# Trunk layer: gMLP, LRU and SSD mixers, gated merge, MLP, norms

A Trainium2 kernel in Tile, and a series of changes to it. Each change is traced through the code, then its result is given.

The kernel RMS-normalizes 1024 rows of `x`, transposes them on the TensorEngine, and keeps the operands of its projections as a high and a low float32r part, so that each 128-deep step of a projection is three matmuls accumulated in a PSUM tile. Column blocks of `w_in` form a queue of units; `run()` prefetches weights, issues a unit's product, calls its `post`, and advances the generators in `pending`, which carry the multi-stage SSD, LRU and gMLP work on the Tensor, Vector, Scalar and GpSimd engines. Branch results and gates go to DRAM scratch. After `mixers.close()` the pools `act2` and `act3` serve the three branch products, the output projection, the residual `H`, and an MLP whose `up` units alternate with `down` passes. Waits follow from the accesses to tiles and scratch tensors, and each pool tag hands out its slots in the order of first writes.

## The inputs

The reference program's inputs, by name, type and shape:

~~~text
x: float32 [1, 1024, 1024]
norm_mix_g: float32 [1, 1024]
w_in: float32 [1, 1024, 10256]
b_gate: float32 [1, 3, 1024]
gmlp_ln_g: float32 [1, 1024]
gmlp_ln_b: float32 [1, 1024]
gmlp_w_s: float32 [1, 8, 128, 128]
gmlp_b_s: float32 [1, 8, 128]
lru_conv_w: float32 [1, 4, 1024]
lru_conv_b: float32 [1, 1024]
lru_w_r: float32 [1, 8, 128, 128]
lru_b_r: float32 [1, 1024]
lru_w_i: float32 [1, 8, 128, 128]
lru_b_i: float32 [1, 1024]
lru_lambda: float32 [1, 1024]
ssd_conv_w: float32 [1, 4, 2048]
ssd_conv_b: float32 [1, 2048]
ssd_dt_bias: float32 [1, 16]
ssd_a_log: float32 [1, 16]
ssd_d: float32 [1, 16]
ssd_norm_g: float32 [1, 1024]
w_branch_a: float32 [1, 1024, 1024]
w_branch_b: float32 [1, 1024, 1024]
w_branch_c: float32 [1, 1024, 1024]
w_out: float32 [1, 1024, 1024]
norm_mlp_g: float32 [1, 1024]
w_mlp_up: float32 [1, 1024, 4096]
w_mlp_down: float32 [1, 4096, 1024]
final_norm_g: float32 [1024]
~~~

## The kernel

This version passes the check below.

~~~python
from contextlib import ExitStack
import concourse.bass as bass
import concourse.tile as tile
from concourse import mybir
from concourse._compat import with_exitstack
from concourse.masks import make_identity
F32 = mybir.dt.float32
F32R = mybir.dt.float32r
I32 = mybir.dt.int32
AF = mybir.ActivationFunctionType
ALU = mybir.AluOpType
P = 128
T = 1024
D = 1024
KD = D // P
NCH = T // P
HF = 512
EPS = 1e-6
GELU_C = 0.044715
GELU_S = 0.7978845608028654
C_U, C_V, C_XB, C_GATE, C_Z, C_XBC, C_DT, C_G = 0, 1024, 2048, 3072, 4096, 5120, 7168, 7184
VBLOCKS = ((678, 346, True), (0, 340, False), (340, 338, False))
AHEAD = 2
@with_exitstack
def trunk_kernel(ctx: ExitStack, tc: tile.TileContext, x, norm_mix_g, w_in, b_gate, gmlp_ln_g, gmlp_ln_b,
                 gmlp_w_s, gmlp_b_s, lru_conv_w, lru_conv_b, lru_w_r, lru_b_r, lru_w_i, lru_b_i, lru_lambda,
                 ssd_conv_w, ssd_conv_b, ssd_dt_bias, ssd_a_log, ssd_d, ssd_norm_g,
                 w_branch_a, w_branch_b, w_branch_c, w_out, norm_mlp_g, w_mlp_up, w_mlp_down,
                 final_norm_g, out):
    nc = tc.nc
    x, w_in, b_gate, out = x[0], w_in[0], b_gate[0], out[0]
    w_out, w_up, w_dn = w_out[0], w_mlp_up[0], w_mlp_down[0]
    base = ctx.enter_context(tc.tile_pool(name="base", bufs=1))
    wp = ctx.enter_context(tc.tile_pool(name="w", bufs=6))
    rawp = ctx.enter_context(tc.tile_pool(name="raw", bufs=2))
    small = ctx.enter_context(tc.tile_pool(name="small", bufs=1))
    mainp = ctx.enter_context(tc.tile_pool(name="mainps", bufs=2, space=bass.MemoryType.PSUM))
    auxp = ctx.enter_context(tc.tile_pool(name="auxps", bufs=4, space=bass.MemoryType.PSUM))
    dram = ctx.enter_context(tc.tile_pool(name="scratch", bufs=1, space=bass.MemoryType.DRAM))
    normed = ExitStack()
    xp = normed.enter_context(tc.tile_pool(name="xn", bufs=16, side="right"))
    mixers = ExitStack()
    halfp = mixers.enter_context(tc.tile_pool(name="half", bufs=16))
    pools = [mixers.enter_context(tc.tile_pool(name="act", bufs=16))]
    lrup = mixers.enter_context(tc.tile_pool(name="lruw", bufs=1))
    const = mixers.enter_context(tc.tile_pool(name="const", bufs=1))
    uid = [0]
    def nm(s):
        uid[0] += 1
        return f"{s}_{uid[0]}"
    def act(shape=(P, T), dt=F32):
        return pools[0].tile(list(shape), dt, tag="act", name=nm("a"))
    def half_(shape=(P, HF), dt=F32):
        return halfp.tile(list(shape), dt, tag="half", name=nm("h"))
    def aux():
        return auxp.tile([P, HF], F32, tag="aux", name=nm("aux"))
    def sm(n, tag, dt=F32, bufs=None):
        return small.tile([P, n], dt, tag=tag, name=nm(tag), bufs=bufs)
    tt = nc.vector.tensor_tensor
    stt = nc.vector.scalar_tensor_tensor
    ts = nc.vector.tensor_scalar
    actv = nc.scalar.activation
    mm = nc.tensor.matmul
    def hsl(h):
        return slice(h * HF, h * HF + HF)
    g_row = act()
    rows = []
    for c in range(4):
        t = act()
        nc.sync.dma_start(out=t, in_=x[c * P:(c + 1) * P, :])
        if c == 0:
            nc.scalar.dma_start(out=g_row, in_=norm_mix_g[0].partition_broadcast(P))
        rows.append(t)
    ident = base.tile([P, P], F32, name="ident")
    make_identity(nc, ident)
    ones = const.tile([P, P], F32, name="ones")
    nc.vector.memset(ones, 1.0)
    tri = const.tile([P, P], F32, name="tri")
    nc.gpsimd.affine_select(out=tri, in_=ones, pattern=[[1, P]], compare_op=ALU.is_ge, fill=0.0,
                            base=0, channel_multiplier=-1)
    neg = const.tile([P, P], F32, name="neg")
    ts(out=neg, in0=tri, scalar1=-1.0, scalar2=3.0e38, op0=ALU.add, op1=ALU.mult)
    eps4 = base.tile([P, 1], F32, name="eps4")
    nc.vector.memset(eps4, 4.0 * EPS)
    def rsqrt_col(dst, v, scale, e):
        ve, r, q = sm(1, "rsq_v", bufs=2), sm(1, "rsq_r", bufs=2), sm(1, "rsq_q", bufs=2)
        ts(out=ve, in0=v, scalar1=scale, scalar2=e, op0=ALU.mult, op1=ALU.add)
        ts(out=r.bitcast(I32), in0=ve.bitcast(I32), scalar1=1, scalar2=None, op0=ALU.arith_shift_right)
        ts(out=r.bitcast(I32), in0=r.bitcast(I32), scalar1=-1.0, scalar2=float(0x5F3759DF), op0=ALU.mult, op1=ALU.add)
        for i in range(3):
            stt(out=q, in0=r, scalar=ve, in1=r, op0=ALU.mult, op1=ALU.mult)
            ts(out=q, in0=q, scalar1=-0.5, scalar2=1.5, op0=ALU.mult, op1=ALU.add)
            tt(out=(dst if i == 2 else r), in0=r, in1=q, op=ALU.mult)
    def row_rms(row, junk):
        ssum = sm(1, "ssum", bufs=2)
        actv(junk, row, AF.Square, accum_out=ssum)
        rs = sm(1, "rs", bufs=2)
        rsqrt_col(rs, ssum, 1.0 / D, EPS)
        return rs
    def split(dst_hi, dst_lo, src, eng=None):
        actv(dst_hi, src, AF.Copy)
        (eng or nc.vector).tensor_tensor(out=dst_lo, in0=src, in1=dst_hi.bitcast(F32), op=ALU.subtract)
    class Pairs:
        def __init__(self, *new):
            self.t, self.new = {}, new
        def tile(self, part, half, kp):
            if (part, half, kp) not in self.t:
                self.t[part, half, kp] = self.new[half % len(self.new)]((P, 4, 2, P), F32R)
            return self.t[part, half, kp]
        def rhs(self, part, k, half):
            return self.tile(part, half, k // 2)[:, :, k % 2, :]
        def tok(self, part, k, c):
            return self.tile(part, c // 4, k // 2)[:, c % 4, k % 2, :]
    class Whole:
        def __init__(self, hi, lo):
            self.p = (hi, lo)
        def rhs(self, part, k, half):
            return self.p[part][k][:, hsl(half)]
    def norm_rows(row, g):
        xn = act()
        rs = row_rms(row, xn)
        stt(out=xn, in0=row, scalar=rs, in1=g, op0=ALU.mult, op1=ALU.mult)
        return xn
    def transpose_rows(xn, c, dst):
        for q in range(2):
            ps = aux()
            for i in range(4):
                k = q * 4 + i
                nc.tensor.transpose(out=ps[:, i * P:(i + 1) * P], in_=xn[:, k * P:(k + 1) * P], identity=ident)
            for kp in range(2):
                pv = ps[:, kp * 256:kp * 256 + 256].rearrange("p (k l) -> p k l", k=2)
                h_ = dst.tile(0, c // 4, q * 2 + kp)[:, c % 4]
                actv(h_, pv, AF.Copy)
                tt(out=dst.tile(1, c // 4, q * 2 + kp)[:, c % 4], in0=pv, in1=h_.bitcast(F32), op=ALU.subtract)
    def w_pair(in_w):
        if not in_w:
            return act((P, 2, HF), F32R), act((P, 2, HF), F32R)
        return [wp.tile([P, 2, HF], F32R, tag="w", name=nm("wb")) for _ in range(2)]
    def v_weights(bi):
        c0, n, has_dt = VBLOCKS[bi]
        nt = n + (16 if has_dt else 0)
        out_ = []
        for k2 in range(4):
            raw = rawp.tile([P, 2, HF], F32, tag="raw", name=nm("raw"))
            rsl = slice(k2 * 256, k2 * 256 + 256)
            nc.sync.dma_start(out=raw[:, :, :n], in_=w_in[rsl, C_V + c0:C_V + c0 + n].rearrange("(k p) e -> p k e", p=P))
            if has_dt:
                nc.sync.dma_start(out=raw[:, :, n:nt], in_=w_in[rsl, C_DT:C_DT + 16].rearrange("(k p) e -> p k e", p=P))
            if bi == 1:
                hi, lo = w_pair(k2 < 3)
                split(hi[:, :, :nt], lo[:, :, :nt], raw[:, :, :nt])
                out_ += [(hi[:, k, :nt], lo[:, k, :nt]) for k in range(2)]
            else:
                for k in range(2):
                    hi, lo = half_(dt=F32R), half_(dt=F32R)
                    split(hi[:, :nt], lo[:, :nt], raw[:, k, :nt])
                    out_.append((hi[:, :nt], lo[:, :nt]))
        return out_
    X = Pairs(lambda shape, dt_: xp.tile(list(shape), dt_, tag="xn", name=nm("xn")))
    def columns(name, parts):
        n = sum(a.shape[0] for a in parts)
        rws = const.tile([n, P], F32, name=name + "_r")
        r = 0
        for a in parts:
            nc.gpsimd.dma_start(out=rws[r:r + a.shape[0], :], in_=a)
            r += a.shape[0]
        ps = aux()
        nc.tensor.transpose(out=ps[:, :n], in_=rws[:n, :], identity=ident[:n, :n])
        cols = const.tile([P, n], F32, name=name)
        nc.vector.tensor_copy(out=cols, in_=ps[:, :n])
        return cols
    def rows_of(a):
        return a.rearrange("(n p) -> n p", p=P)
    def softplus(dst, v):
        n = v.shape[-1]
        buf = half_()
        na, z, z2, p = (buf[:, i * P:i * P + n] for i in range(4))
        stt(out=na, in0=v, scalar=-1.0, in1=v, op0=ALU.mult, op1=ALU.min)
        actv(na, na, AF.Exp)
        ts(out=z, in0=na, scalar1=2.0, scalar2=None, op0=ALU.add)
        nc.vector.reciprocal(out=z, in_=z)
        tt(out=z, in0=na, in1=z, op=ALU.mult)
        tt(out=z2, in0=z, in1=z, op=ALU.mult)
        ts(out=p, in0=z2, scalar1=2.0 / 17, scalar2=2.0 / 15, op0=ALU.mult, op1=ALU.add)
        for m in (13, 11, 9, 7, 5, 3, 1):
            tt(out=p, in0=p, in1=z2, op=ALU.mult)
            ts(out=p, in0=p, scalar1=2.0 / m, scalar2=None, op0=ALU.add)
        tt(out=p, in0=p, in1=z, op=ALU.mult)
        stt(out=dst, in0=v, scalar=0.0, in1=p, op0=ALU.max, op1=ALU.add)
    def gelu2(dst, ps, w):
        sq = act()[:, :w]
        actv(sq, ps, AF.Square)
        stt(out=sq, in0=sq, scalar=1.0 / GELU_C, in1=ps, op0=ALU.add, op1=ALU.mult)
        actv(sq, sq, AF.Tanh, scale=GELU_S * GELU_C)
        stt(out=dst, in0=sq, scalar=1.0, in1=ps, op0=ALU.add, op1=ALU.mult)
    dtb = const.tile([P, 16], F32, name="dtb")
    nc.gpsimd.dma_start(out=dtb, in_=ssd_dt_bias[0].partition_broadcast(P))
    al = const.tile([P, 16], F32, name="al")
    nc.gpsimd.dma_start(out=al, in_=ssd_a_log[0].partition_broadcast(P))
    dtr = const.tile([P, NCH, 16], F32, name="dtr")
    v2 = [act() for _ in range(NCH)]
    def v_chunk(bi, wk, c):
        c0, n, has_dt = VBLOCKS[bi]
        nt = n + (16 if has_dt else 0)
        ps = aux()
        i = 0
        for k in range(KD):
            for a, w in ((0, 0), (0, 1), (1, 0)):
                mm(ps[:, :nt], X.tok(a, k, c), wk[k][w], start=(i == 0), stop=(i == 3 * KD - 1))
                i += 1
        gelu2(v2[c][:, c0:c0 + n], ps[:, :n], n)
        if has_dt:
            tt(out=dtr[:, c, :], in0=ps[:, n:nt], in1=dtb, op=ALU.add)
    def v_block(bi, wk):
        for c in range(NCH):
            v_chunk(bi, wk, c)
    for c in range(NCH + 1):
        if c < NCH:
            xn = norm_rows(rows[c], g_row)
            if c == 0:
                wv0 = v_weights(0)
            if c < 4:
                t = act()
                nc.sync.dma_start(out=t, in_=x[(c + 4) * P:(c + 5) * P, :])
                rows.append(t)
            transpose_rows(xn, c, X)
        if c:
            v_chunk(0, wv0, c - 1)
    wv1 = v_weights(1)
    va = columns("va", [b_gate.rearrange("k (n p) -> (k n) p", p=P), rows_of(gmlp_ln_g[0]), rows_of(gmlp_ln_b[0]),
                        rows_of(lru_conv_b[0]), rows_of(lru_b_r[0]), rows_of(lru_b_i[0]), rows_of(lru_lambda[0]),
                        rows_of(ssd_norm_g[0]), rows_of(ssd_conv_b[0]),
                        lru_conv_w[0].rearrange("k (n p) -> (k n) p", p=P)])
    BG, LNG, LNB, LCB, LBR, LBI, LAM, SNG, SCB, LCW = 0, 24, 32, 40, 48, 56, 64, 72, 80, 96
    vb = columns("vb", [ssd_conv_w[0].rearrange("k (n p) -> (k n) p", p=P)])
    vh = base.tile([P, P], F32, name="vh")
    ts(out=vh, in0=va, scalar1=0.5, scalar2=None, op0=ALU.mult)
    scw = const.tile([P, 64], F32, name="scw")
    ts(out=scw, in0=vb, scalar1=0.5, scalar2=None, op0=ALU.mult)
    dt = const.tile([P, NCH, 16], F32, name="dt")
    softplus(dt.rearrange("p c h -> p (c h)"), dtr.rearrange("p c h -> p (c h)"))
    na = const.tile([P, 16], F32, name="na")
    actv(na, al, AF.Exp)
    nlam = const.tile([P, 8], F32, name="nlam")
    ts(out=nlam, in0=va[:, LAM:LAM + 8], scalar1=-1.0, scalar2=None, op0=ALU.mult)
    spl = const.tile([P, 8], F32, name="spl")
    softplus(spl, nlam)
    s1 = const.tile([P, 8], F32, name="s1")
    ts(out=s1, in0=spl, scalar1=-2.0, scalar2=None, op0=ALU.mult)
    s2 = const.tile([P, 8], F32, name="s2")
    ts(out=s2, in0=spl, scalar1=-4.0, scalar2=None, op0=ALU.mult)
    wv2 = v_weights(2)
    v_block(1, wv1)
    adt = const.tile([P, NCH, 16], F32, name="adt")
    ts(out=adt, in0=dt, scalar1=-1.0, scalar2=None, op0=ALU.mult)
    tt(out=adt, in0=adt, in1=na.unsqueeze(1).to_broadcast([P, NCH, 16]), op=ALU.mult)
    adt_f = adt.rearrange("p c h -> p (c h)")
    ps_a = aux()
    mm(ps_a[:, :P], tri, adt_f, start=True, stop=True)
    mm(ps_a[:, P:2 * P], ones, adt_f, start=True, stop=True)
    acs = const.tile([P, P], F32, name="acs")
    nc.vector.tensor_copy(out=acs, in_=ps_a[:, :P])
    nacs = const.tile([P, P], F32, name="nacs")
    ts(out=nacs, in0=acs, scalar1=-1.0, scalar2=None, op0=ALU.mult)
    etot = const.tile([P, P], F32, name="etot")
    actv(etot, ps_a[:, P:2 * P], AF.Exp)
    w2 = const.tile([P, NCH, 16], F32, name="w2")
    w2f = w2.rearrange("p c h -> p (c h)")
    tt(out=w2f, in0=ps_a[:, P:2 * P], in1=acs, op=ALU.subtract)
    actv(w2f, w2f, AF.Exp)
    tt(out=w2f, in0=w2f, in1=dt.rearrange("p c h -> p (c h)"), op=ALU.mult)
    acs_d = dram.tile([2, P, P], F32, name="acs_d")
    nc.tensor.transpose(out=ps_a[:, 2 * P:3 * P], in_=acs, identity=ident)
    acsT = const.tile([P, 2, P], F32, name="acsT")
    nc.vector.tensor_copy(out=acsT[:, 0, :], in_=ps_a[:, 2 * P:3 * P])
    actv(acsT[:, 1, :], ps_a[:, 2 * P:3 * P], AF.Exp)
    nc.gpsimd.dma_start(out=acs_d.rearrange("t r l -> r t l"), in_=acsT)
    acs_v = acs_d.rearrange("t (c h) l -> t c h l", h=16)
    dcol = const.tile([P, 8], F32, name="dcol")
    dv = ssd_d[0].rearrange("(t h) -> h t", h=2)
    for h in range(2):
        nc.gpsimd.dma_start(out=dcol[64 * h:64 * h + 64, :], in_=dv[h].partition_broadcast(64))
    def wtile(src, n=[0]):
        raw = rawp.tile([P, KD, P], F32, tag="raw", name=nm("raw"))
        nc.sync.dma_start(out=raw, in_=src.rearrange("(k p) e -> p k e", p=P))
        hi = wp.tile([P, KD, P], F32R, tag="w", name=nm("wh"))
        lo = wp.tile([P, KD, P], F32R, tag="w", name=nm("wl"))
        n[0] += 1
        split(hi, lo, raw, nc.gpsimd if n[0] % 3 == 0 else nc.vector)
        return hi, lo
    queue, ready, pending = [], [], []
    def unit(src, a, post):
        queue.append((src, a, post))
    def later(gen):
        pending.append(gen)
    def step():
        for g_ in list(pending):
            try:
                next(g_)
            except StopIteration:
                pending.remove(g_)
    def ahead(n):
        while len(ready) < min(n, len(queue)):
            ready.append(wtile(queue[len(ready)][0]))
    def product(ps, w, a, halves=(0, 1)):
        n = 0
        for k in range(KD):
            for wi, ai in ((0, 0), (0, 1), (1, 0)):
                for h in halves:
                    mm(ps[:, hsl(h)], w[wi][:, k, :], a.rhs(ai, k, h), start=(n == 0), stop=(n == 3 * KD - 1))
                n += 1
    def run():
        while queue:
            ahead(AHEAD + 1)
            src, a, post = queue.pop(0)
            w = ready.pop(0)
            ps = mainp.tile([P, T], F32, tag="ps", name=nm("ps"))
            product(ps, w, a)
            post(ps)
            step()
    def unit_in(col, post):
        unit(w_in[:, col:col + P], X, post)
    def conv(dst, ps, taps, bias):
        actv(dst, ps, AF.Identity, scale=taps[3], bias=bias)
        for j in (1, 2, 3):
            stt(out=dst[:, j:], in0=ps[:, :T - j], scalar=taps[3 - j], in1=dst[:, j:], op0=ALU.mult, op1=ALU.add)
    yd = {b: dram.tile([KD, P, T], F32, name=f"y{b}_d") for b in "abc"}
    gd = [dram.tile([KD, P, T], F32, name=f"g{b}_d") for b in range(3)]
    def ssd_units(g):
        S = {}
        def xbc(key, ct):
            def post(ps):
                c = act()
                conv(c, ps, [scw[:, j * 16 + ct:j * 16 + ct + 1] for j in range(4)], vh[:, SCB + ct:SCB + ct + 1])
                t = act()
                actv(t, c, AF.Tanh)
                stt(out=c, in0=t, scalar=1.0, in1=c, op0=ALU.add, op1=ALU.mult)
                S[key] = c
                if key == "x1":
                    later(ssd_stages(g, S))
            unit_in(C_XBC + ct * P, post)
        def z(j):
            def post(ps):
                t = act()
                actv(t, ps, AF.Tanh, scale=0.5)
                stt(out=t, in0=t, scalar=1.0, in1=ps, op0=ALU.add, op1=ALU.mult)
                S["z", j] = t
            unit_in(C_Z + (2 * g + j) * P, post)
        xbc("b", 8 + g)
        xbc("c", 12 + g)
        xbc("x0", 2 * g)
        xbc("x1", 2 * g + 1)
        z(0)
        z(1)
    def ssd_stages(g, S):
        Bf, Cf, Xf = S["b"], S["c"], (S["x0"], S["x1"])
        hs = slice(4 * g, 4 * g + 4)
        Bt = act((P, NCH, P))
        xdt, xw, E, cb, pv, er, sq = {}, {}, {}, {}, {}, {}, {}
        def tok(c):
            return slice(c * P, (c + 1) * P)
        def rows_in(half):
            for q in (2 * half, 2 * half + 1):
                e = E[q] = act((P, 2, 4, P))
                for cc in range(2):
                    nc.gpsimd.dma_start(out=e[:, cc], in_=acs_v[0, 2 * q + cc, hs, :].partition_broadcast(P))
        def s1_(half):
            for q in (2 * half, 2 * half + 1):
                ps = aux()
                for cc in range(2):
                    for j in range(2):
                        o = cc * 256 + j * P
                        nc.tensor.transpose(out=ps[:, o:o + P], in_=Xf[j][:, tok(2 * q + cc)], identity=ident)
                ev = ps.rearrange("p (c h d) -> p c h d", c=2, h=4)
                xdt[q], xw[q] = half_((P, 2, 4, 64)), half_((P, 2, 4, 64))
                tt(out=xdt[q], in0=ev, in1=dt[:, 2 * q:2 * q + 2, hs].unsqueeze(3).to_broadcast([P, 2, 4, 64]), op=ALU.mult)
                tt(out=xw[q], in0=ev, in1=w2[:, 2 * q:2 * q + 2, hs].unsqueeze(3).to_broadcast([P, 2, 4, 64]), op=ALU.mult)
            ps = aux()
            for i in range(4):
                nc.tensor.transpose(out=ps[:, tok(i)], in_=Bf[:, tok(half * 4 + i)], identity=ident)
            actv(Bt[:, half * 4:half * 4 + 4, :], ps.rearrange("p (c n) -> p c n", c=4), AF.Copy)
            cb[half] = aux()
            for i in range(4):
                c = half * 4 + i
                mm(cb[half][:, tok(i)], Bf[:, tok(c)], Cf[:, tok(c)], start=True, stop=True)
            for q in (2 * half, 2 * half + 1):
                e = E[q]
                for cc in range(2):
                    for h in range(4):
                        col = (2 * q + cc) * 16 + 4 * g + h
                        stt(out=e[:, cc, h, :], in0=e[:, cc, h, :], scalar=nacs[:, col:col + 1], in1=neg, op0=ALU.add, op1=ALU.min)
                actv(e, e, AF.Exp)
                for cc in range(2):
                    i = (2 * q + cc) % 4
                    tt(out=e[:, cc], in0=e[:, cc], in1=cb[half][:, tok(i)].unsqueeze(1).to_broadcast([P, 4, P]), op=ALU.mult)
        def s2_(half):
            for j in range(2):
                t = er[half, j] = half_((P, 4, P))
                for h in range(2):
                    nc.gpsimd.dma_start(out=t[64 * h:64 * h + 64], in_=acs_v[1, half * 4:half * 4 + 4, 4 * g + 2 * j + h, :].partition_broadcast(64))
            for q in (2 * half, 2 * half + 1):
                if q == 0:
                    pv[0] = half_((P, 2, 256))
                    nc.gpsimd.memset(pv[0][:, 0, :], 0.0)
                st = aux()
                for cc in range(2):
                    mm(st[:, cc * 256:cc * 256 + 256], Bt[:, 2 * q + cc, :], xw[q][:, cc].rearrange("p h d -> p (h d)"), start=True, stop=True)
                for cc in range(2):
                    c = 2 * q + cc
                    if c == NCH - 1:
                        continue
                    if cc == 1:
                        pv[q + 1] = half_((P, 2, 256))
                    dst = pv[(c + 1) // 2][:, (c + 1) % 2, :]
                    for h in range(4):
                        col = c * 16 + 4 * g + h
                        o = slice(h * 64, h * 64 + 64)
                        stt(out=dst[:, o], in0=pv[q][:, cc, o], scalar=etot[:, col:col + 1],
                            in1=st[:, cc * 256 + h * 64:cc * 256 + h * 64 + 64], op0=ALU.mult, op1=ALU.add)
        def s3_(half):
            tk = hsl(half)
            for j in range(2):
                yo, yi = aux(), aux()
                for i in range(4):
                    c = half * 4 + i
                    mm(yo[:, tok(i)], pv[c // 2][:, c % 2, j * P:(j + 1) * P], Cf[:, tok(c)], start=True, stop=True)
                for i in range(4):
                    c = half * 4 + i
                    for h in range(2):
                        mm(yi[64 * h:64 * h + 64, tok(i)], xdt[c // 2][:, c % 2, 2 * j + h, :], E[c // 2][:, c % 2, 2 * j + h, :], start=True, stop=True)
                y = er[half, j].rearrange("p c l -> p (c l)")
                Z = S["z", j]
                tt(out=y, in0=yo, in1=y, op=ALU.mult)
                tt(out=y, in0=yi, in1=y, op=ALU.add)
                stt(out=y, in0=Xf[j][:, tk], scalar=dcol[:, 2 * g + j:2 * g + j + 1], in1=y, op0=ALU.mult, op1=ALU.add)
                tt(out=Z[:, tk], in0=y, in1=Z[:, tk], op=ALU.mult)
                sq[half, j] = half_()
                actv(sq[half, j], Z[:, tk], AF.Square)
            nc.gpsimd.tensor_tensor(out=sq[half, 0], in0=sq[half, 0], in1=sq[half, 1], op=ALU.add)
        def s4_(half):
            tk = hsl(half)
            vs = aux()
            mm(vs, ones, sq[half, 0], start=True, stop=True)
            r, q = half_(), half_()
            actv(r, vs, AF.Sqrt, scale=1.0 / 256, bias=eps4)
            nc.vector.reciprocal(out=r, in_=r)
            tt(out=q, in0=r, in1=r, op=ALU.mult)
            stt(out=q, in0=vs, scalar=256 * 4.0 * EPS, in1=q, op0=ALU.add, op1=ALU.mult)
            ts(out=q, in0=q, scalar1=-0.5 / 256, scalar2=1.5, op0=ALU.mult, op1=ALU.add)
            tt(out=r, in0=r, in1=q, op=ALU.mult)
            for j in range(2):
                Z = S["z", j]
                stt(out=Z[:, tk], in0=Z[:, tk], scalar=va[:, SNG + 2 * g + j:SNG + 2 * g + j + 1], in1=r, op0=ALU.mult, op1=ALU.mult)
                nc.gpsimd.dma_start(out=yd["c"][2 * g + j][:, tk], in_=Z[:, tk])
        rows_in(0)
        yield
        s1_(0)
        yield
        s2_(0)
        yield
        s3_(0)
        rows_in(1)
        yield
        s1_(1)
        s4_(0)
        yield
        s2_(1)
        yield
        s3_(1)
        yield
        s4_(1)
    def lru_units(h):
        S = {}
        def post_x(ps):
            xb = S["xb"] = act()
            conv(xb, ps, [va[:, LCW + j * 8 + h:LCW + j * 8 + h + 1] for j in range(4)], va[:, LCB + h:LCB + h + 1])
            wraw = lrup.tile([P, 256], F32, tag="lr", name=nm("lr"))
            nc.sync.dma_start(out=wraw[:, :P], in_=lru_w_r[0, h])
            nc.sync.dma_start(out=wraw[:, P:], in_=lru_w_i[0, h])
            S["w"] = [lrup.tile([P, 256], F32R, tag=f"lw{i}", name=nm("lw")) for i in range(2)]
            split(S["w"][0], S["w"][1], wraw)
            S["xs"] = []
            for half in range(2):
                p_ = half_(dt=F32R), half_(dt=F32R)
                split(p_[0], p_[1], xb[:, hsl(half)])
                S["xs"].append(p_)
        def post_g(ps):
            S["g2"] = act()
            gelu2(S["g2"], ps, T)
            later(stages())
        def stages():
            xb, w = S["xb"], S["w"]
            y = act()
            for half in range(2):
                tk = hsl(half)
                tri_ = []
                for q in range(2):
                    ps = aux()
                    for n, (wi, ai) in enumerate(((0, 0), (0, 1), (1, 0))):
                        mm(ps, w[wi][:, q * P:(q + 1) * P], S["xs"][half][ai], start=(n == 0), stop=(n == 2))
                    t = half_()
                    o = (LBR, LBI)[q] + h
                    actv(t, ps, AF.Tanh, scale=0.5, bias=vh[:, o:o + 1])
                    tri_.append(t)
                tr, ti = tri_
                m = half_()
                actv(m, tr, AF.Exp, scale=s2[:, h:h + 1], bias=s2[:, h:h + 1])
                actv(tr, tr, AF.Tanh, scale=s1[:, h:h + 1], bias=s1[:, h:h + 1])
                stt(out=m, in0=m, scalar=1.0, in1=tr, op0=ALU.add, op1=ALU.mult)
                stt(out=tr, in0=m, scalar=2.0, in1=m, op0=ALU.add, op1=ALU.mult)
                nc.gpsimd.tensor_scalar(out=m, in0=m, scalar1=1.0, scalar2=1.0, op0=ALU.mult, op1=ALU.add)
                actv(tr, tr, AF.Sqrt, scale=-1.0 / 16)
                stt(out=ti, in0=ti, scalar=1.0, in1=xb[:, tk], op0=ALU.add, op1=ALU.mult)
                nc.gpsimd.tensor_tensor(out=ti, in0=ti, in1=tr, op=ALU.mult)
                nc.vector.tensor_tensor_scan(out=y[:, tk], data0=m, data1=ti, initial=(0.0 if half == 0 else y[:, HF - 1:HF]),
                                             op0=ALU.mult, op1=ALU.add)
            nc.gpsimd.tensor_tensor(out=S["g2"], in0=y, in1=S["g2"], op=ALU.mult)
            nc.gpsimd.dma_start(out=yd["b"][h], in_=S["g2"])
            yield
        unit_in(C_XB + h * P, post_x)
        unit_in(C_GATE + h * P, post_g)
    def gmlp_setup():
        bs = act((P, 8, P))
        nc.gpsimd.dma_start(out=bs, in_=gmlp_b_s[0].partition_broadcast(P))
        nc.gpsimd.tensor_scalar(out=bs, in0=bs, scalar1=0.5, scalar2=0.0, op0=ALU.mult, op1=ALU.add)
        wT = act((P, 8, P))
        wr = act((P, 8, P))
        nc.gpsimd.dma_start(out=wr, in_=gmlp_w_s[0].rearrange("g t s -> t g s"))
        nc.gpsimd.affine_select(out=wr, in_=wr, pattern=[[0, 8], [-1, P]], compare_op=ALU.is_ge, fill=0.0,
                                base=0, channel_multiplier=1)
        for q in range(2):
            ps = aux()
            for i in range(4):
                nc.tensor.transpose(out=ps[:, i * P:(i + 1) * P], in_=wr[:, q * 4 + i, :], identity=ident)
            actv(wT[:, q * 4:q * 4 + 4, :], ps.rearrange("p (c n) -> p c n", c=4), AF.Copy)
        for q in range(2):
            ps = aux()
            mm(ps, ones, wT[:, q * 4:q * 4 + 4, :].rearrange("p c n -> p (c n)"), start=True, stop=True)
            for i in range(4):
                g = q * 4 + i
                stt(out=bs[:, g, :], in0=ps[:, i * P:(i + 1) * P], scalar=vh[:, LNB + g:LNB + g + 1], in1=bs[:, g, :], op0=ALU.mult, op1=ALU.add)
        return wT, bs
    G = []
    def gmlp_unit(g):
        def stages(u2):
            vg = act((P, NCH, P))
            nc.gpsimd.dma_start(out=vg, in_=vn_d[:, g * P:(g + 1) * P].rearrange("(c p) d -> p c d", p=P))
            yield
            if not G:
                G.extend(gmlp_setup())
            wT, bs = G
            y = act()
            for half in range(2):
                ps = aux()
                for i in range(4):
                    mm(ps[:, i * P:(i + 1) * P], vg[:, half * 4 + i, :], wT[:, g, :], start=True, stop=True)
                stt(out=y[:, hsl(half)].rearrange("p (c t) -> p c t", t=P), in0=ps.rearrange("p (c t) -> p c t", t=P),
                    scalar=vh[:, LNG + g:LNG + g + 1], in1=bs[:, g, :].unsqueeze(1).to_broadcast([P, 4, P]), op0=ALU.mult, op1=ALU.add)
            nc.gpsimd.tensor_tensor(out=y, in0=y, in1=u2, op=ALU.mult)
            nc.gpsimd.dma_start(out=yd["a"][g], in_=y)
        def post(ps):
            u2 = act()
            gelu2(u2, ps, T)
            later(stages(u2))
        unit_in(C_U + g * P, post)
    def gate_unit(br, e):
        def post(ps):
            t = act()
            actv(t, ps, AF.Tanh, scale=0.5, bias=vh[:, BG + br * 8 + e:BG + br * 8 + e + 1])
            nc.gpsimd.dma_start(out=gd[br][e], in_=t)
        unit_in(C_G + br * D + e * P, post)
    gates = [(br, e) for br in (2, 1, 0) for e in range(8)]
    def some_gates(n):
        for i in range(n):
            gate_unit(*gates.pop(0))
    for r in range(4):
        ssd_units(r)
        some_gates(2)
        lru_units(2 * r)
        some_gates(1)
        lru_units(2 * r + 1)
        some_gates(2 if r < 3 else 0)
    for g in range(8):
        gmlp_unit(g)
    some_gates(3)
    ahead(AHEAD)
    v_block(2, wv2)
    vn_d = dram.tile([T, D], F32, name="vn_d")
    for c in range(NCH):
        st = sm(12, "bst")
        for i in range(2):
            nc.vector.bn_stats(out=st[:, 6 * i:6 * i + 6], in_=v2[c][:, hsl(i)])
        mv = sm(2, "bmv")
        nc.vector.bn_aggr(out=mv, in_=st.rearrange("p (a b) -> p a b", b=6))
        rs = sm(1, "lrs")
        rsqrt_col(rs, mv[:, 1:2], 1.0, 4.0 * EPS)
        ts(out=v2[c], in0=v2[c], scalar1=mv[:, 0:1], scalar2=rs, op0=ALU.subtract, op1=ALU.mult)
        nc.gpsimd.dma_start(out=vn_d[c * P:(c + 1) * P, :], in_=v2[c])
    run()
    while pending:
        step()
    some_gates(len(gates))
    ahead(AHEAD)
    mixers.close()
    pools[0] = ctx.enter_context(tc.tile_pool(name="act2", bufs=27, reuse_waits="tile"))
    late = []
    def act3(shape=(P, T), dt=F32):
        return late[0].tile(list(shape), dt, tag="act3", name=nm("b"))
    def load_y(b, k):
        raw = rawp.tile([P, T], F32, tag="raw", name=nm("raw"))
        nc.sync.dma_start(out=raw, in_=yd[b][k])
        new = act3 if b == "b" else act
        h_, l_ = new(dt=F32R), new(dt=F32R)
        split(h_, l_, raw)
        return h_, l_
    md = {b: dram.tile([KD, P, T], F32, name=f"m{b}_d") for b in "cb"}
    Y = {b: Whole([], []) for b in "cba"}
    M = Pairs(act3)
    def load_next(b, k):
        h_, l_ = load_y(b, k)
        Y[b].p[0].append(h_)
        Y[b].p[1].append(l_)
    def branch_unit(b, br, w, e, before, nxt):
        def post(ps):
            t = act()
            nc.scalar.dma_start(out=t, in_=gd[br][e])
            if before:
                mc = act()
                nc.scalar.dma_start(out=mc, in_=md[before][e])
            stt(out=t, in0=t, scalar=1.0, in1=ps, op0=ALU.add, op1=ALU.mult)
            if before:
                (nc.vector if b == "a" else nc.gpsimd).tensor_tensor(out=t, in0=t, in1=mc, op=ALU.add)
            if b != "a":
                nc.gpsimd.dma_start(out=md[b][e], in_=t)
            else:
                for half in range(2):
                    tv = t[:, hsl(half)].rearrange("p (c l) -> p c l", c=4)
                    h_, l_ = M.rhs(0, e, half), M.rhs(1, e, half)
                    actv(h_, tv, AF.Copy, scale=0.5)
                    stt(out=l_, in0=tv, scalar=0.5, in1=h_.bitcast(F32), op0=ALU.mult, op1=ALU.subtract)
            if nxt:
                load_next(nxt, e)
        unit(w[0][:, e * P:(e + 1) * P], Y[b], post)
    for k in range(KD):
        load_next("c", k)
    run()
    normed.close()
    late.append(ctx.enter_context(tc.tile_pool(name="act3", bufs=16, side="right", reuse_waits="tile")))
    for b, br, w, before, nxt in (("c", 2, w_branch_c, None, "b"), ("b", 1, w_branch_b, "c", "a"), ("a", 0, w_branch_a, "b", None)):
        for e in range(KD):
            branch_unit(b, br, w, e, before, nxt)
    run()
    wo = [[], []]
    for nb in range(2):
        for k2 in range(4):
            raw = rawp.tile([P, 2, HF], F32, tag="raw", name=nm("raw"))
            nc.sync.dma_start(out=raw, in_=w_out[k2 * 256:k2 * 256 + 256, hsl(nb)].rearrange("(k p) e -> p k e", p=P))
            hi, lo = w_pair(nb == 0 and k2 < 3)
            split(hi, lo, raw)
            wo[nb] += [(hi[:, k, :], lo[:, k, :]) for k in range(2)]
    g_row2 = act()
    nc.scalar.dma_start(out=g_row2, in_=norm_mlp_g[0].partition_broadcast(P))
    H = []
    N = Pairs(act, act3)
    def out_products(ps, nb, c, ks):
        for k in ks:
            for a, w in ((0, 0), (0, 1), (1, 0)):
                mm(ps, M.tok(a, k, c), wo[nb][k][w], start=(k == 0 and a + w == 0), stop=(k == KD - 1 and a == 1))
    for cp in range(NCH // 2):
        pss = [aux(), aux()]
        for i in range(2):
            h = act()
            nc.scalar.dma_start(out=h, in_=x[(2 * cp + i) * P:(2 * cp + i + 1) * P, :])
            H.append(h)
        for ks in (range(KD - 1), (KD - 1,)):
            for i in range(2):
                out_products(pss[i], 0, 2 * cp + i, ks)
        for i in range(2):
            h = H[2 * cp + i]
            tt(out=h[:, hsl(0)], in0=pss[i], in1=h[:, hsl(0)], op=ALU.add)
    done = None
    for c in range(NCH):
        ps = aux()
        out_products(ps, 1, c, range(KD))
        tt(out=H[c][:, hsl(1)], in0=ps, in1=H[c][:, hsl(1)], op=ALU.add)
        xn = norm_rows(H[c], g_row2)
        if done is not None:
            transpose_rows(done, c - 1, N)
        done = xn
    NF = w_up.shape[1] // 256
    up = {}
    def up_post(f):
        def post(ps):
            parts = []
            for half in range(2):
                r = act()[:, :HF]
                actv(r, ps[:, hsl(half)], AF.Relu)
                actv(r, r, AF.Square)
                t = act3((P, 2, HF), F32R)
                split(t[:, 0], t[:, 1], r)
                parts.append((t[:, 0], t[:, 1]))
            up[f] = parts
        return post
    for f in range(2 * NF):
        unit(w_up[:, f * P:(f + 1) * P], N, up_post(f))
    def down_weights(fb):
        res = []
        for f in range(2):
            raw = rawp.tile([P, T], F32, tag="raw", name=nm("raw"))
            nc.sync.dma_start(out=raw, in_=w_dn[(fb * 2 + f) * P:(fb * 2 + f + 1) * P, :])
            hi, lo = act(dt=F32R), act(dt=F32R)
            split(hi, lo, raw)
            res.append((hi, lo))
        return res
    fg = None
    def down(fb, wd, last):
        sums = {}
        for c in range(NCH):
            for nb in range(2):
                ps = aux()
                i = 0
                for f in range(2):
                    for a, w in ((0, 0), (0, 1), (1, 0)):
                        mm(ps, up[2 * fb + f][c // 4][a][:, (c % 4) * P:(c % 4 + 1) * P], wd[f][w][:, hsl(nb)], start=(i == 0), stop=(i == 5))
                        i += 1
                tt(out=H[c][:, hsl(nb)], in0=ps, in1=H[c][:, hsl(nb)], op=ALU.add)
                if last:
                    o = act()[:, :HF]
                    ss = sm(1, f"fs{nb}", bufs=2)
                    actv(o, H[c][:, hsl(nb)], AF.Square, accum_out=ss)
                    sums[nb] = ss
            if last:
                tt(out=sums[0], in0=sums[0], in1=sums[1], op=ALU.add)
                rs = sm(1, "rs", bufs=2)
                rsqrt_col(rs, sums[0], 1.0 / D, EPS)
                for nb in range(2):
                    o = act()[:, :HF]
                    stt(out=o, in0=H[c][:, hsl(nb)], scalar=rs, in1=fg[:, hsl(nb)], op0=ALU.mult, op1=ALU.mult)
                    (nc.sync, nc.scalar)[nb].dma_start(out=out[c * P:(c + 1) * P, hsl(nb)], in_=o)
    def next_units(n, split_halves=False):
        ahead(n + 1)
        us = [(queue.pop(0), ready.pop(0)) for _ in range(n)]
        pss = [mainp.tile([P, T], F32, tag="ps", name=nm("ps")) for _ in range(n)]
        if split_halves:
            for half in range(2):
                for (u, w), ps in zip(us, pss):
                    product(ps, w, u[1], (half,))
                if half == 0:
                    transpose_rows(done, NCH - 1, N)
            for (u, w), ps in zip(us, pss):
                u[2](ps)
        else:
            for (u, w), ps in zip(us, pss):
                product(ps, w, u[1])
                u[2](ps)
    next_units(2, True)
    for fb in range(NF):
        wd = down_weights(fb)
        if fb == NF - 1:
            fg = act()
            nc.scalar.dma_start(out=fg, in_=final_norm_g.partition_broadcast(P))
        else:
            next_units(2)
        down(fb, wd, fb == NF - 1)
_INS = ['x', 'norm_mix_g', 'w_in', 'b_gate', 'gmlp_ln_g', 'gmlp_ln_b', 'gmlp_w_s', 'gmlp_b_s', 'lru_conv_w',
        'lru_conv_b', 'lru_w_r', 'lru_b_r', 'lru_w_i', 'lru_b_i', 'lru_lambda', 'ssd_conv_w', 'ssd_conv_b',
        'ssd_dt_bias', 'ssd_a_log', 'ssd_d', 'ssd_norm_g', 'w_branch_a', 'w_branch_b', 'w_branch_c', 'w_out',
        'norm_mlp_g', 'w_mlp_up', 'w_mlp_down', 'final_norm_g']
_OUTS = [((1, 1024, 1024), 'float32')]
def kernel(**inputs):
    import numpy as _np
    import concourse.bacc as _bacc
    import concourse.tile as _tile
    from concourse import mybir as _mybir
    from concourse.bass_utils import run_bass_kernel_spmd as _run
    nc = _bacc.Bacc("TRN2", target_bir_lowering=False, num_devices=1)
    arrays, args = {}, []
    for name in _INS:
        a = _np.ascontiguousarray(inputs[name])
        arrays[f"in_{name}_dram"] = a
        args.append(nc.dram_tensor(f"in_{name}_dram", a.shape, _mybir.dt.from_np(a.dtype), kind="ExternalInput").ap())
    for i, (shape, dtype) in enumerate(_OUTS):
        dt = _mybir.dt.from_np(_np.dtype(dtype))
        args.append(nc.dram_tensor(f"out_{i}_dram", shape, dt, kind="ExternalOutput").ap())
    with _tile.TileContext(nc) as tc:
        trunk_kernel(tc, *args)
    r = _run(nc, [arrays], core_ids=[0])
    return r.results[0]["out_0_dram"]
~~~

## The check

Each version is built for the chip and then run in the instruction-level simulator with its race detector on. The run must end, and the outputs must be finite and agree with the reference within bounds. A version can fail by a data race (a PSUM bank conflict among them), a semaphore race, a deadlock, NaN or inf, wrong values, a read of memory that it has not written, or a refusal by the build. The simulator fills memory that was never written with NaN and refuses most reads of bytes that still belong to an earlier tile. Tile gives a tile its slot at its first write; tiles of one tag take their slots in the order in which the code first writes them, while other ready work may be reordered; a deadlock over slots is found when the kernel is built.

## Change 1, to the kernel above

~~~diff
--- before.py
+++ after.py
@@ -609,13 +609,12 @@
     def load_y(b, k):
         raw = rawp.tile([P, T], F32, tag="raw", name=nm("raw"))
         nc.sync.dma_start(out=raw, in_=yd[b][k])
-        new = act3 if b == "b" else act
-        h_, l_ = new(dt=F32R), new(dt=F32R)
+        h_, l_ = act(dt=F32R), act(dt=F32R)
         split(h_, l_, raw)
         return h_, l_
     md = {b: dram.tile([KD, P, T], F32, name=f"m{b}_d") for b in "cb"}
     Y = {b: Whole([], []) for b in "cba"}
-    M = Pairs(act3)
+    M = Pairs(act)
     def load_next(b, k):
         h_, l_ = load_y(b, k)
         Y[b].p[0].append(h_)
~~~

The change takes the split tiles of `load_y` for every branch, and the tiles of `M`, from the `act2` pool through `act()` instead of `act3`. Two things are to be checked: whether each `Y` set loaded by `load_next` can get `act2` slots while its predecessor is still held, and whether `t`, `mc` and the `M` tiles fit beside `Y["a"]` until its last product has run.

`act2` has 27 slots. In branch "c", `Y["c"]` holds 16 and each `load_next("b", e)` adds 2, so units 0 to 4 bring 26. In unit 5 `t` and then `h_` take the 27th, and `l_` waits. Unit 5's `stt` has read its `ps` by then, so units 6 and 7 get PSUM, and unit 7's last matmul frees 16. In branch "b" unit 5's `mc` waits instead, and `stt` needs only `t`. Both hand-overs work.

In branch "a", all eight products read the 16 tiles of `Y["a"]`. Each even unit adds four `M` tiles, which live until `out_products`: 24 after unit 3. In unit 4, `t` and the two `M` tiles of half 0 make 27 once `mc` is released.

The first `M` tile of half 1 waits, and `t` stays because half 1 is unread. Units 5 and 6 fill both `ps` slots; unit 5's `stt` needs its own `t`, which follows the waiting tile in the tag's order. Unit 7's product gets no `ps`, so `Y["a"]` is never released.

Verdict: it deadlocks.

Result: the version deadlocked.

~~~text
DeadlockException: Deadlock detected!
Tile a_1236_9170 (needed by I-9172, InstActivation from kernel.py::638) is waiting for a slot of tag 'act' of pool 'act2' (bufs=27); all of that tag's slots are held by a_1131_8357, a_1132_8358, a_1140_8425, a_1141_8426, a_1149_8493, a_1150_8494, a_1158_8561, a_1159_8562, a_1167_8629, a_1168_8630, a_1176_8697, a_1177_8698, a_1185_8765, a_1186_8766, a_1194_8833, a_1195_8834, a_1202_8898, a_1203_8899, a_1204_8902, a_1205_8903, a_1218_9032, a_1219_9033, a_1220_9036, a_1221_9037, a_1232_9160, a_1234_9166, a_1235_9167.
Tile ps_1251_9302 (needed by I-9303, InstMatmult from kernel.py::310) is waiting for a slot of tag 'ps' of pool 'mainps' (bufs=2); all of that tag's slots are held by ps_1241_9180, ps_1244_9239.
[cut]
~~~

## Change 2, to the kernel above

~~~diff
--- before.py
+++ after.py
@@ -570,19 +570,18 @@
             nc.gpsimd.dma_start(out=gd[br][e], in_=t)
         unit_in(C_G + br * D + e * P, post)
     gates = [(br, e) for br in (2, 1, 0) for e in range(8)]
-    def some_gates(n):
-        for i in range(n):
-            gate_unit(*gates.pop(0))
     for r in range(4):
         ssd_units(r)
-        some_gates(2)
+        for i in range(2):
+            gate_unit(*gates.pop(0))
         lru_units(2 * r)
-        some_gates(1)
+        gate_unit(*gates.pop(0))
         lru_units(2 * r + 1)
-        some_gates(2 if r < 3 else 0)
-    for g in range(8):
-        gmlp_unit(g)
-    some_gates(3)
+        for i in range(2):
+            gate_unit(*gates.pop(0))
+        if r == 3:
+            for g in range(8):
+                gmlp_unit(g)
     ahead(AHEAD)
     v_block(2, wv2)
     vn_d = dram.tile([T, D], F32, name="vn_d")
@@ -597,9 +596,8 @@
         ts(out=v2[c], in0=v2[c], scalar1=mv[:, 0:1], scalar2=rs, op0=ALU.subtract, op1=ALU.mult)
         nc.gpsimd.dma_start(out=vn_d[c * P:(c + 1) * P, :], in_=v2[c])
     run()
-    while pending:
-        step()
-    some_gates(len(gates))
+    while gates:
+        gate_unit(*gates.pop(0))
     ahead(AHEAD)
     mixers.close()
     pools[0] = ctx.enter_context(tc.tile_pool(name="act2", bufs=27, reuse_waits="tile"))
~~~

The change inlines `some_gates`, queues five gate units in every round with the `gmlp_unit` calls last, and drops the `while pending` loop after the first `run()`. Two things are to be checked: whether every entry of `gd` is written before `branch_unit` reads it, and whether every generator in `pending` finishes while the pools closed by `mixers.close()` still hold its tiles.

`gates` has 3 × 8 = 24 entries. The rounds queue 20 and `while gates` queues four more before any `branch_unit`; `queue` is popped from the front, so every `gd` store precedes its reading DMA. This place holds.

`gmlp_unit(7)` is now the last unit of the first `run()`. Its one `step()` takes the generator to `yield`. The rest, which reads `vg`, `wT`, `bs` and `u2`, resumes after the next `run()`'s first gate unit, past `mixers.close()` and all eight `load_next("c", k)`.

The Trainium skill's SBUF page leaves about 208 KiB usable; `w`, `raw` and `xn` keep 96, so the 108 KiB of `act2` lie over the closed pools and wait for the tiles there. `bs` and `u2` end only once `y` is written, and `y = act()` now comes from `act2`, behind 16 `Y["c"]` tiles. A split of `load_y("c", k)` that falls on those bytes waits, the next one waits behind it in the tag's order, their `raw` tiles fill both slots, and the load after them gets none. The circle is closed.

Verdict: it deadlocks.

Result: the version deadlocked.

~~~text
DeadlockException: Deadlock detected!
Tile raw_1019_7486 (needed by I-7487, InstDMACopy from kernel.py::609) is waiting for a slot of tag 'raw' of pool 'raw' (bufs=2); all of that tag's slots are held by raw_1013_7474, raw_1016_7480.
If the tiles on a line above must be live at the same time, raise bufs= for their tag or give some of them another tag.
  line 783, in kernel: with _tile.TileContext(nc) as tc:
~~~

## Change 3, to the kernel above

~~~diff
--- before.py
+++ after.py
@@ -41,7 +41,7 @@
     xp = normed.enter_context(tc.tile_pool(name="xn", bufs=16, side="right"))
     mixers = ExitStack()
     halfp = mixers.enter_context(tc.tile_pool(name="half", bufs=16))
-    pools = [mixers.enter_context(tc.tile_pool(name="act", bufs=16))]
+    pools = [mixers.enter_context(tc.tile_pool(name="act", bufs=15))]
     lrup = mixers.enter_context(tc.tile_pool(name="lruw", bufs=1))
     const = mixers.enter_context(tc.tile_pool(name="const", bufs=1))
     uid = [0]
@@ -63,9 +63,17 @@
     mm = nc.tensor.matmul
     def hsl(h):
         return slice(h * HF, h * HF + HF)
+    def v_load(bi, k2, pool):
+        c0, n, has_dt = VBLOCKS[bi]
+        raw = pool.tile([P, 2, HF], F32, tag="raw", name=nm("raw")) if pool else act((P, 2, HF))
+        rsl = slice(k2 * 256, k2 * 256 + 256)
+        nc.sync.dma_start(out=raw[:, :, :n], in_=w_in[rsl, C_V + c0:C_V + c0 + n].rearrange("(k p) e -> p k e", p=P))
+        if has_dt:
+            nc.sync.dma_start(out=raw[:, :, n:n + 16], in_=w_in[rsl, C_DT:C_DT + 16].rearrange("(k p) e -> p k e", p=P))
+        return raw
     g_row = act()
     rows = []
-    for c in range(4):
+    for c in range(NCH):
         t = act()
         nc.sync.dma_start(out=t, in_=x[c * P:(c + 1) * P, :])
         if c == 0:
~~~

The change cuts the mixers' `act` pool to 15 slots, loads all eight row tiles of `x` up front, and adds a function `v_load` that nothing calls. Two things are to be checked: whether `rows[c]` is the right chunk for each `norm_rows` call with the loop's own loads still in place, and whether 15 slots cover the tiles that `ssd_stages` and `lru_units` hold together.

The first loop now appends chunks 0 to 7 as `rows[0]` to `rows[7]`. The main loop's `if c < 4` still loads chunks 4 to 7, but `rows.append(t)` puts those at indices 8 to 11, and `norm_rows(rows[c], g_row)` stops at 7. Each call gets chunk `c`; an extra tile has no reader and holds a slot only for its DMA.

In code order `g_row` and eight rows hold 9 slots, and the first `xn` makes 10. Afterwards each row given up is replaced by one `v2` tile. Block 1 holds eight `v2`, two weight tiles from `w_pair` and `sq`: 11.

In a round, B, C, `x0`, `x1`, `Bt`, two `z` and two `E` tiles are 9, and a gate's `t` makes 10. `rows_in(1)` follows the last read of `E[0]` and `E[1]`. When the LRU's `sq` and `S["g2"]` join `xb`, B and `Bt` are dead: 10 again. The gMLP stages need fewer. With at most 11 of 15 live, earlier code always frees the next slot. `v_load` is never called.

Verdict: it passes the check.

Result: the version passed the check.

## Change 4, to the kernel above

~~~diff
--- before.py
+++ after.py
@@ -719,9 +719,10 @@
             for nb in range(2):
                 ps = aux()
                 i = 0
-                for f in range(2):
+                nf = len(wd)
+                for f in range(nf):
                     for a, w in ((0, 0), (0, 1), (1, 0)):
-                        mm(ps, up[2 * fb + f][c // 4][a][:, (c % 4) * P:(c % 4 + 1) * P], wd[f][w][:, hsl(nb)], start=(i == 0), stop=(i == 5))
+                        mm(ps, up[2 * fb + f][c // 4][a][:, (c % 4) * P:(c % 4 + 1) * P], wd[f][w][:, hsl(nb)], start=(i == 0), stop=(i == 3 * nf - 1))
                         i += 1
                 tt(out=H[c][:, hsl(nb)], in0=ps, in1=H[c][:, hsl(nb)], op=ALU.add)
                 if last:
@@ -735,7 +736,11 @@
                 rsqrt_col(rs, sums[0], 1.0 / D, EPS)
                 for nb in range(2):
                     o = act()[:, :HF]
-                    stt(out=o, in0=H[c][:, hsl(nb)], scalar=rs, in1=fg[:, hsl(nb)], op0=ALU.mult, op1=ALU.mult)
+                    if c < NCH - 1:
+                        actv(o, H[c][:, hsl(nb)], AF.Identity, scale=rs)
+                        nc.gpsimd.tensor_tensor(out=o, in0=o, in1=fg[:, hsl(nb)], op=ALU.mult)
+                    else:
+                        stt(out=o, in0=H[c][:, hsl(nb)], scalar=rs, in1=fg[:, hsl(nb)], op0=ALU.mult, op1=ALU.mult)
                     (nc.sync, nc.scalar)[nb].dma_start(out=out[c * P:(c + 1) * P, hsl(nb)], in_=o)
     def next_units(n, split_halves=False):
         ahead(n + 1)
@@ -754,14 +759,15 @@
                 product(ps, w, u[1])
                 u[2](ps)
     next_units(2, True)
-    for fb in range(NF):
+    for fb in range(NF - 1):
         wd = down_weights(fb)
-        if fb == NF - 1:
+        last = fb == NF - 2
+        next_units(2)
+        if last:
+            wd += down_weights(fb + 1)
             fg = act()
             nc.scalar.dma_start(out=fg, in_=final_norm_g.partition_broadcast(P))
-        else:
-            next_units(2)
-        down(fb, wd, fb == NF - 1)
+        down(fb, wd, last)
 _INS = ['x', 'norm_mix_g', 'w_in', 'b_gate', 'gmlp_ln_g', 'gmlp_ln_b', 'gmlp_w_s', 'gmlp_b_s', 'lru_conv_w',
         'lru_conv_b', 'lru_w_r', 'lru_b_r', 'lru_w_i', 'lru_b_i', 'lru_lambda', 'ssd_conv_w', 'ssd_conv_b',
         'ssd_dt_bias', 'ssd_a_log', 'ssd_d', 'ssd_norm_g', 'w_branch_a', 'w_branch_b', 'w_branch_c', 'w_out',
~~~

The change merges the last two `down` passes into one over four `up` entries, and scales most final rows with `actv` and a GpSimd multiply. Two things are to be checked: whether each `ps` group in `down` pairs the right `up` and `wd` entries between one start and one stop, and whether `act2` has slots for eight `wd` tiles, `fg`, `H` and the `o` tiles.

For a merged pass `fb` is `NF - 2`. `wd` lists the weights of blocks `2 * fb` and `2 * fb + 1`, then those that `down_weights(fb + 1)` appends, so `wd[f]` meets `up[2 * fb + f]` for `f` 0 to 3. The preceding `next_units(2)` made the last two `up` entries; in all, 2 + 2(NF - 1) units run, as many as were queued. Each `f` gives three matmuls, so `i` runs 0 to `3 * nf - 1`: 6 or 12 matmuls per `ps`, the first with start and the last with stop. The sums stay complete.

During that `next_units(2)`, `act2` holds 8 `H`, 8 half-0 `N` tiles, 4 `wd` and one `r`: 21. The `N` tiles die with the last product. Then 8 `H`, 8 `wd` and `fg` are 17, and one `o` at a time makes 18 of 27. The four `up` entries are 8 tiles of `act3`, beside 8 of `N`: 16 of 16.

`actv` applies `rs` per partition; the GpSimd multiply reads `o` and `fg`, both in SBUF, before the store.

Verdict: it passes the check.

Result: the version passed the check.

## Change 5, to the kernel above

~~~diff
--- before.py
+++ after.py
@@ -696,7 +696,7 @@
                 r = act()[:, :HF]
                 actv(r, ps[:, hsl(half)], AF.Relu)
                 actv(r, r, AF.Square)
-                t = act3((P, 2, HF), F32R)
+                t = act((P, 2, HF), F32R)
                 split(t[:, 0], t[:, 1], r)
                 parts.append((t[:, 0], t[:, 1]))
             up[f] = parts
@@ -714,7 +714,6 @@
         return res
     fg = None
     def down(fb, wd, last):
-        sums = {}
         for c in range(NCH):
             for nb in range(2):
                 ps = aux()
@@ -724,19 +723,11 @@
                         mm(ps, up[2 * fb + f][c // 4][a][:, (c % 4) * P:(c % 4 + 1) * P], wd[f][w][:, hsl(nb)], start=(i == 0), stop=(i == 5))
                         i += 1
                 tt(out=H[c][:, hsl(nb)], in0=ps, in1=H[c][:, hsl(nb)], op=ALU.add)
-                if last:
-                    o = act()[:, :HF]
-                    ss = sm(1, f"fs{nb}", bufs=2)
-                    actv(o, H[c][:, hsl(nb)], AF.Square, accum_out=ss)
-                    sums[nb] = ss
             if last:
-                tt(out=sums[0], in0=sums[0], in1=sums[1], op=ALU.add)
-                rs = sm(1, "rs", bufs=2)
-                rsqrt_col(rs, sums[0], 1.0 / D, EPS)
-                for nb in range(2):
-                    o = act()[:, :HF]
-                    stt(out=o, in0=H[c][:, hsl(nb)], scalar=rs, in1=fg[:, hsl(nb)], op0=ALU.mult, op1=ALU.mult)
-                    (nc.sync, nc.scalar)[nb].dma_start(out=out[c * P:(c + 1) * P, hsl(nb)], in_=o)
+                o = act()
+                rs = row_rms(H[c], o)
+                stt(out=o, in0=H[c], scalar=rs, in1=fg, op0=ALU.mult, op1=ALU.mult)
+                nc.sync.dma_start(out=out[c * P:(c + 1) * P, :], in_=o)
     def next_units(n, split_halves=False):
         ahead(n + 1)
         us = [(queue.pop(0), ready.pop(0)) for _ in range(n)]
~~~

The change allocates the `up` tiles with `act` instead of `act3`, and normalizes and stores each final row whole through `row_rms`. Two things are to be checked: whether a blocked `up` tile's `act2` slot, with `H`, `N` and `wd` held, is freed by work not waiting on that tile, and whether `row_rms` reads `H[c]` after both halves are final and is done with `o` before `stt` writes it.

Before the second of two `up` units in `next_units(2)`, `act2` holds 8 `H`, 8 half-0 `N` tiles, 4 `wd`, 4 tiles of `up[2 * fb]` and `up[2 * fb + 1]`, and 2 of the first new unit: 26. The second unit's `r` is the 27th, so its first `t` waits, and `r` waits with it.

`down(fb, wd, ...)` follows in the code but needs none of these. Its `up` entries and `wd` are written, its sums go to `aux` PSUM, and it adds into `H`; before the last pass it takes no `act()` tile. The second unit's product already has its own `ps` of the two. So the pass runs to its end and releases 4 `wd` and 4 `up` tiles, and `t` gets a slot. The last pass starts no unit: 8 + 4 + 4 + `fg` + `o` is 18.

`if last:` stands after the `nb` loop, so both halves of `H[c]` are added before `row_rms` reads it. `stt` needs `rs`, computed from the accumulator of the same Square that wrote `o`, so it overwrites `o` after that instruction.

Verdict: it passes the check.

Result: the version passed the check.
